# A change to a kernel

A Trainium2 kernel in raw Bass. Each change is traced through the code before it is run; then its result is given, and at the end why.

## The inputs

From the reference program:

~~~python
D_MODEL = 1024
BATCH = 1
SEQ = 512
DEPTH = 1
DEC_BATCH = 8
DEC_SEQ = 1
PAST_LEN = 4096
PAGE_SIZE = 128
D_MIX = D_MODEL
D_NSA = D_MIX // 2
D_CONV = D_MIX - D_NSA
HEAD_DIM = 64
N_HEADS = D_NSA // HEAD_DIM
N_KV = 2
GQ = N_HEADS // N_KV
CONV_W = 3
CMP_STRIDE = 16
CMP_RATIO = 2
CMP_LEN = CMP_STRIDE * CMP_RATIO
CMP_HIDDEN = 2 * HEAD_DIM
SLC_LEN = 64
N_SELECT = 16
WINDOW = 512
WIN_QBLOCK = 128
SLC_QBLOCK = 32
N_BUCKETS = 32
MAX_DISTANCE = 128
N_GROUPS = 4
N_EXP = 8
TOP_K = 2
D_FF = 256
ALPHA = (2 * DEPTH) ** 0.25
BETA = (8 * DEPTH) ** -0.25
NEG = -1e30
FORCE = 1e6
N_IN = D_NSA + 6 * N_KV * HEAD_DIM + 3 * N_HEADS + 3 * D_CONV
kernel_name = 'hymba_conv_nsa_hmoe_decode_step'
~~~

The reference program's inputs, by name, type and shape:

~~~text
x_prompt: float32 [1, 512, 1024]
x_sample: float32 [8, 1, 1024]
cache_kv: float32 [1, 320, 128, 4, 2, 64]
page_table: int32 [8, 32]
cache_win: float32 [1, 8, 512, 2, 2, 64]
state_conv: float32 [1, 8, 2, 512]
w_in: float32 [1, 1024, 2840]
conv_w: float32 [1, 3, 512]
pe_k: float32 [1, 32, 64]
pe_v: float32 [1, 32, 64]
w_ck1: float32 [1, 32, 64, 128]
w_ck2: float32 [1, 128, 64]
w_cv1: float32 [1, 32, 64, 128]
w_cv2: float32 [1, 128, 64]
g_nsa: float32 [1, 512]
g_conv: float32 [1, 512]
w_out: float32 [1, 1024, 1024]
ln1_g: float32 [1, 1024]
ln1_b: float32 [1, 1024]
w_rg: float32 [1, 1024, 4]
b_rg: float32 [1, 4]
w_re: float32 [1, 1024, 32]
b_re: float32 [1, 32]
w_eg: float32 [1, 4, 8, 1024, 256]
w_eu: float32 [1, 4, 8, 1024, 256]
w_ed: float32 [1, 4, 8, 256, 1024]
ln2_g: float32 [1, 1024]
ln2_b: float32 [1, 1024]
rel_bias: float32 [32, 8]
~~~

## The kernel

This version passes the check below. Parts that the changes do not touch are left out, as marked.

~~~python
from contextlib import ExitStack
import math
import numpy as np
import concourse.bass as bass
from concourse import mybir
F32 = mybir.dt.float32
I32 = mybir.dt.int32
U32 = mybir.dt.uint32
ACT = mybir.ActivationFunctionType
ALU = mybir.AluOpType
AX = mybir.AxisListType.X
ds = bass.ds
P = 128
D = 1024
KT = D // P
SEQ, DB = 512, 8
TOK = SEQ + DB
HALF = TOK // 2
QT = SEQ // P
TT = QT + 1
HD, NKV, GQ = 64, 2, 4
NH = NKV * GQ
DG = NH * HD
# ... lines 24 to 31 left out
NCMP = CHUNKS - 1
PCH = SEQ // STRIDE
PCMP = PCH - 1
# ... lines 35 to 40 left out
NEG = -1e30
# ... lines 42 to 48 left out
CAP = 96
# ... lines 50 to 52 left out
O_KV = DG
# ... lines 54 to 96 left out
    at, out = 0, {}
# ... lines 98 to 103 left out
class Own:
    def __init__(self, engine, sem):
        self.engine, self.sem, self.n, self.turn = engine, sem, 0, None
    def did(self, instruction):
        instruction.then_inc(self.sem, 1)
        self.n += 1
    def settle(self):
        self.engine.wait_ge(self.sem, self.n if self.turn is None else self.turn + self.n)
    def enter(self, turn, per):
        self.turn, self.start, self.per = turn * per, self.n, per
# ... lines 114 to 121 left out
def project(nc, ctx, io, psum, long, mid):
    def sb(name, shape, dt=F32):
        return ctx.enter_context(nc.sbuf_tensor(name, shape, dt))
    def sem(name):
        return ctx.enter_context(nc.semaphore(name))
# ... lines 127 to 133 left out
    rows_in = sb("rows_in", [16, DG])
# ... lines 135 to 147 left out
    def cA(name, rows=P):
        at, full = io.where[name]
        return hA[0:rows, at:at + full.shape[1]]
    def c0(name, rows=P):
        return long.c0(name, rows)
    ident = c0("ident")
# ... lines 154 to 177 left out
    def _(sp):
        for t in range(QT):
            sp.dma_start(xin[:, t, :], io.x_prompt[0, t * P:(t + 1) * P, :]).then_inc(x_loaded, 16)
        sp.dma_start(xin[0:DB, QT, :], io.x_sample.rearrange("b s d -> (b s) d")).then_inc(x_loaded, 16)
        for c in range(2):
            for g in range(NKV):
                for i in range(2):
                    col = g * GQ * HD + (2 * c + i) * HD
                    sp.dma_start(wring[:, c, :, i * P + g * HD:i * P + (g + 1) * HD],
                                 w_in[:, :, col:col + HD]).then_inc(w_loaded[c], 16)
        sp.dma_start(wgate[:, :, :], w_in[:, :, O_GATE:O_GATE + GATES]).then_inc(gate_w_loaded, 16)
        for c in range(2):
            sp.wait_ge(mtile, 2 * c + 2)
            col = O_KV + 3 * c * P
            sp.dma_start(wring[:, c, :, :], w_in[:, :, col:col + 3 * P]).then_inc(w_loaded[c], 16)
# ... lines 193 to 207 left out
        sp.dma_start(io.new_kv_sample, long.kvtok[0:DB, QT, 0:4 * KVW]).then_inc(stores, 16)
        sp.dma_start(io.fresh, long.kvtok[0:DB, QT, :]).then_inc(stores, 16)
        sp.dma_start(io.new_win_sample[:, WIN - 1, :], long.kvtok[0:DB, QT, 4 * KVW:]).then_inc(stores, 16)
# ... lines 211 to 213 left out
        sp.wait_ge(stores, 16 * (2 * QT + 6 + DB + 1))
    @block.scalar
    def _(act):
        act.dma_start(long.consts[:, :], io.c0).then_inc(consts_loaded, 16)
        act.dma_start(hA[:, :], io.cA).then_inc(consts_loaded, 16)
        act.dma_start(rows_in[:, :], io.state_conv.rearrange("b j c -> (b j) c")).then_inc(small_loaded, 16)
# ... lines 220 to 238 left out
        for m in range(11):
# ... lines 240 to 243 left out
            elif m < 10:
                act.copy(kvT[:, m - 4, 0:HALF], src).then_inc(mt_act, 1)
# ... lines 246 to 249 left out
        for t in range(TT):
            n = P if t < QT else DB
            act.wait_ge(kvt_made, 2 * t + 1)
            act.copy(long.kvtok[0:n, t, 0:4 * P], psum[0:n, 6, :]).then_inc(kvt_act, 1)
        act.wait_ge(mt_dve, 10)
        for i in range(2):
            for g in range(NKV):
                for par in range(2):
                    src = kvT[g * HD:(g + 1) * HD, i, 0:SEQ].rearrange(
                        "p (c j q) -> p q j c", q=2, j=JP)[:, par]
                    act.copy(mid.xTp[par * HD:(par + 1) * HD, 2 * i + g, :, :], src).then_inc(relaid, 1)
        act.wait_ge(relaid, 8)
        with act.Fori(0, CT) as ct:
            for h in range(2):
# ... lines 264 to 266 left out
                act.copy(chT[:, h * HALF:(h + 1) * HALF], psum[:, 4 + h, 0:HALF]).then_inc(mt_act, 1)
    @block.tensor
    def _(pe):
# ... lines 270 to 338 left out
        for t in range(TT):
# ... lines 340 to 349 left out
            pe.transpose(psum[0:n, 7, 2 * P:2 * P + GATES], gateT[:, t * P:t * P + n],
                         ident[0:GATES, 0:GATES]).then_inc(kvt_made, 1)
# ... lines 352 to 369 left out
    def _(dve):
        own = Own(dve, own_dve)
# ... lines 372 to 380 left out
        def small_tables():
# ... lines 382 to 392 left out
            dve.tensor_tensor(mid.idx[:, :, :],
                              mid.pages[:, :].unsqueeze(2).to_broadcast([P, 16, 16]),
                              cA("cidx").unsqueeze(1).to_broadcast([P, 16, 16]), ALU.add).then_inc(misc_dve, 1)
# ... lines 396 to 422 left out
        for t in range(TT):
# ... lines 424 to 426 left out
            dve.tensor_copy(long.gates[0:n, t, :], psum[0:n, 7, 2 * P:2 * P + GATES]).then_inc(kvt_dve, 1)
# ... lines 428 to 434 left out
        dve.sem_inc(mt_cc, 1)
        dve.sem_inc(mt_cb, 1)
        with dve.Fori(0, CT) as ct:
# ... lines 438 to 456 left out
            dve.tensor_copy(ukeep[:, ds(ct, 1), :], u[:, SEQ:SEQ + 10].unsqueeze(1)).then_inc(u_made, 1)
# ... lines 458 to 471 left out
def compress(nc, ctx, io, psum, long, mid):
    def sb(name, shape, dt=F32):
        return ctx.enter_context(nc.sbuf_tensor(name, shape, dt))
    def sem(name):
        return ctx.enter_context(nc.semaphore(name))
    w1 = sb("w1", [P, 2, NJ, P])
    w2 = sb("w2", [P, 2, HD])
    cT = sb("cT", [P, 2, NKV, JP, CHUNKS])
# ... lines 480 to 488 left out
    st = sb("st", [NH, 2, 4])
    pT = sb("pT", [P, 2, 4 * NH])
    ident = long.c0("ident")
# ... lines 492 to 520 left out
        (use for use in TICKET if use[2] == (0 if use[0] == "c" else 1)), key=TICKET.get))}
    @block.sync
    def _(sp):
# ... lines 524 to 528 left out
        def window(b, u, landed):
            sp.dma_start(wraw[:, u, :, :].rearrange("p t c -> p (t c)"),
                         io.cache_win[ds(b, 1)].rearrange("b (p t) c -> (b p) (t c)", t=4)
                         ).then_inc(win_loaded[u], 16)
            sp.wait_ge(win_loaded[u], landed)
            sp.dma_start(wraw[0:1, u, 0, :], io.fresh[ds(b, 1), 4 * KVW:]).then_inc(win_new[u], 16)
# ... lines 535 to 550 left out
    def _(pe):
# ... lines 552 to 558 left out
        def transposes(b, unit, fills):
# ... lines 560 to 563 left out
            for f in fills:
                done = b * 8 + 4 * unit + f // 2
                pe.wait_ge(c_act if f % 2 else c_dve, (done if unit == 0 and f < 2 else done - 1) + 1)
                for j in range(2):
                    for h in range(2):
                        last = pe.transpose(psum[:, f % 4, j * CHUNKS + h * P:j * CHUNKS + (h + 1) * P],
                                            mid.raw[:, 2 * u + h, 2 * f + j, n * KVW:(n + 1) * KVW], ident)
# ... lines 571 to 595 left out
        def use(b, kind, u, i):
# ... lines 597 to 599 left out
            if kind == "w" and i == 0:
                pe.wait_ge(win_loaded[u], b * 8 + 16)
                pe.wait_ge(win_new[u], b * 8 + 16)
                for n in range(4):
                    last = pe.transpose(psum[:, 7, n * P:(n + 1) * P], wraw[:, u, n, 0:KVW], ident)
# ... lines 605 to 610 left out
            elif (kind, i) in (("w", 2), ("c", 1)):
                pe.wait_ge(prob_made, b * 2 + SOFT[kind, u] + 1)
                for n in range(4 if kind == "w" else 2):
                    m = NCMP - P if kind == "c" and n == 1 else P
                    last = pe.matmul(psum[0:m, 7, n * NH:(n + 1) * NH], sc[:, x, n * P:n * P + m],
                                     ident[0:NH, 0:NH], start=True, stop=True)
            elif kind == "w":
                for g in range(NKV):
                    for n in range(4):
                        last = pe.matmul(psum[0:HD, 7, g * GQ:(g + 1) * GQ],
                                         wraw[:, u, n, KVW + g * HD:KVW + (g + 1) * HD],
                                         pT[:, 1, n * NH + g * GQ:n * NH + (g + 1) * GQ], start=n == 0, stop=n == 3)
            else:
                pe.wait_ge(o_dve, b * 2 + 2 * u + 3)
                for g in range(NKV):
                    for n in range(2):
                        m = P if n == 0 else NCMP - P
                        last = pe.matmul(psum[0:HD, 7, g * GQ:(g + 1) * GQ], vc[0:m, n, g * HD:(g + 1) * HD],
                                         pT[0:m, 0, n * NH + g * GQ:n * NH + (g + 1) * GQ], start=n == 0, stop=n == 1)
# ... lines 630 to 644 left out
        for n in range(4):
            for r in range(2):
                for j in range(JP):
                    last = pe.matmul(psum[:, 4, n * 32:n * 32 + PCMP], w1[:, n // 2, r * JP + j, :],
                                     mid.xTp[:, n, j, r:r + PCMP], start=r + j == 0, stop=r + j == JP)
        last.then_inc(h_made, 1)
        pe.wait_ge(h_act, 4 * DB + 1)
        for g in range(NKV):
            pe.matmul(psum[g * HD:(g + 1) * HD, 6, 0:PCMP], w2[:, 0, :], hid[:, 0, g * 32:g * 32 + PCMP],
                      start=True, stop=True)
            last = pe.matmul(psum[0:PCMP, 6, P + g * HD:P + (g + 1) * HD], hid[:, 0, 64 + g * 32:64 + g * 32 + PCMP],
# ... lines 656 to 658 left out
    def _(act):
        act.wait_ge(bias_read, 1)
        def rows_in(b, unit, fills):
            for f in fills:
                act.wait_ge(c_made, b * 16 + 8 * unit + f + 1)
                for g in range(NKV):
                    for j in range(2):
                        last = act.copy(cT[j * HD:(j + 1) * HD, unit % 2, g, f, :],
                                        psum[g * HD:(g + 1) * HD, f % 4, j * CHUNKS:(j + 1) * CHUNKS])
                last.then_inc(c_act, 1)
        act.sem_inc(c_act, 1)
        with act.Fori(0, DB // 2) as pair:
            b = pair * 2
            rows_in(b, 0, range(1, JP, 2))
            for s in range(8):
                if s < 6:
                    rows_in(b, s // 2 + 1, range(4 * (s % 2) + 1, 4 * (s % 2) + 4, 2))
                act.wait_ge(h_made, b * 4 + s + 1)
                n = s % 4 // 2
                act.activation(hid[:, s % 2, 0:NCMP], psum[:, 4 + s % 2, 0:NCMP], ACT.Gelu_apprx_tanh,
                               bias=cbias[:, n:n + 1]).then_inc(h_act, 1)
                for kind, u, i in PLAN[s] + (PLAN[8] if s == 7 else []):
                    if (kind, i) in (("c", 0), ("w", 1)):
# ... lines 682 to 684 left out
                        act.activation(ex[:, x, 0:m], sc[:, x, 0:m], ACT.Exp, bias=st[:, x, 0:1],
                                       accum_out=st[:, x, 1:2]).then_inc(exp_made, 1)
        act.wait_ge(h_made, 4 * DB + 1)
        own = Own(act, own_act)
        own.did(act.activation(hid[:, 0, 0:64].rearrange("p (g c) -> p g c", c=32)[:, :, 0:PCMP],
                               psum[:, 4, 0:64].rearrange("p (g c) -> p g c", c=32)[:, :, 0:PCMP],
                               ACT.Gelu_apprx_tanh, bias=cbias[:, 0:1]))
        act.activation(hid[:, 0, 64:128].rearrange("p (g c) -> p g c", c=32)[:, :, 0:PCMP],
                       psum[:, 4, 64:128].rearrange("p (g c) -> p g c", c=32)[:, :, 0:PCMP],
                       ACT.Gelu_apprx_tanh, bias=cbias[:, 1:2]).then_inc(h_act, 1)
    @block.vector
    def _(dve):
        own = Own(dve, own_dve)
        dve.wait_ge(bias_made, 1)
        dve.tensor_copy(cbias[:, :], psum[:, 7, 0:2]).then_inc(bias_read, 1)
        def rows_in(b, unit, fills):
            for f in fills:
                dve.wait_ge(c_made, b * 16 + 8 * unit + f + 1)
                for g in range(NKV):
                    for j in range(2):
                        last = dve.tensor_copy(cT[j * HD:(j + 1) * HD, unit % 2, g, f, :],
                                               psum[g * HD:(g + 1) * HD, f % 4, j * CHUNKS:(j + 1) * CHUNKS])
                last.then_inc(c_dve, 1)
# ... lines 708 to 716 left out
        def use(b, kind, u, i):
# ... lines 718 to 721 left out
            elif (kind, i) in (("c", 0), ("w", 1)):
                m = NCMP if kind == "c" else WIN
                bias = long.b_cs[:, 0:NCMP] if kind == "c" else long.b_win[:, :]
                n = b * 2 + SOFT[kind, u] + 1
                dve.tensor_tensor(sc[:, x, 0:m], psum[0:NH, 7, 0:m], bias, ALU.add).then_inc(b_dve, 1)
                dve.wait_ge(b_dve, b * USES + TICKET[kind, u, i] + 2)
                dve.tensor_reduce(st[:, x, 0:1], sc[:, x, 0:m], AX, ALU.max, negate=True).then_inc(neg_max, 1)
                dve.wait_ge(exp_made, n)
                own.did(dve.reciprocal(st[:, x, 2:3], st[:, x, 1:2]))
                own.settle()
                dve.tensor_scalar(sc[:, x, 0:m], ex[:, x, 0:m], st[:, x, 2:3], None, ALU.mult).then_inc(prob_made, 1)
            elif (kind, i) == ("w", 2):
                dve.tensor_copy(pT[:, 1, 0:4 * NH], psum[:, 7, 0:4 * NH]).then_inc(b_dve, 1)
            elif (kind, i) == ("c", 1):
# ... lines 736 to 738 left out
                own.settle()
                for n in range(2):
                    m = P if n == 0 else NCMP - P
                    own.did(dve.tensor_reduce(long.pgT[0:m, n, ds(b * 2 + 2 * u, 2)],
                                              pT[0:m, 0, n * NH:(n + 1) * NH].rearrange("p (g r) -> p g r", g=NKV),
                                              AX, ALU.add))
            else:
                dve.tensor_copy(long.oT[:, x, ds(b * 8 + 8 * u, 8)], psum[0:HD, 7, 0:NH]).then_inc(b_dve, 1)
        dve.sem_inc(c_dve, 1)
        dve.sem_inc(o_dve, 1)
        dve.sem_inc(b_dve, 1)
        with dve.Fori(0, DB // 2) as pair:
            b = pair * 2
            own.enter(pair, 12)
            rows_in(b, 0, range(0, JP, 2))
            for u in range(2):
                dve.tensor_copy(q8[:, u, :], long.q8[:, ds(b + u, 1), :].rearrange("p a h -> p (a h)")
                                ).then_inc(q_staged, 1)
            for s in range(8):
                if s < 6:
                    rows_in(b, s // 2 + 1, range(4 * (s % 2), 4 * (s % 2) + 4, 2))
# ... lines 760 to 768 left out
        own.did(dve.tensor_copy(long.kcp[:, :], psum[:, 6, 0:PCMP]))
        own.did(dve.tensor_copy(long.vcp[:, :], psum[0:PCMP, 6, P:2 * P]))
def select(nc, ctx, io, psum, long):
    def sb(name, shape, dt=F32):
        return ctx.enter_context(nc.sbuf_tensor(name, shape, dt))
    def sem(name):
        return ctx.enter_context(nc.semaphore(name))
    R = DB * NKV
# ... lines 777 to 779 left out
    at = sb("at", [R, 2, 8], U32)
# ... lines 781 to 786 left out
    row = sb("row", [R, 16])
# ... lines 788 to 794 left out
    made, read = sem("s_made"), sem("s_read")
# ... lines 796 to 803 left out
    def _(pe):
# ... lines 805 to 812 left out
        pe.transpose(psum[0:16, 2, 0:R], row[:, :], c0("ident", R)[:, 0:R])
# ... lines 814 to 824 left out
    def _(dve):
        own = Own(dve, own_dve)
        def then(instruction):
            own.did(instruction)
            own.settle()
# ... lines 830 to 835 left out
        then(dve.match_replace(rest_[:, :], top[:, 0, :], imp[:, :], NEG))
# ... lines 837 to 849 left out
        then(dve.tensor_tensor(hot[:, :, :], c0("iota", R)[:, 0:PAGES].unsqueeze(1).to_broadcast([R, 16, PAGES]),
                               page[:, :].unsqueeze(2).to_broadcast([R, 16, PAGES]), ALU.is_equal))
        dve.wait_ge(made, 2)
        then(dve.tensor_copy(tabs[:, :], psum[0:R, 1, 0:PAGES]))
        then(dve.tensor_tensor(hot[:, :, :], hot[:, :, :],
                               tabs[:, :].unsqueeze(1).to_broadcast([R, 16, PAGES]), ALU.mult))
        then(dve.tensor_reduce(row[:, :], hot[:, :, :], AX, ALU.add))
# ... lines 857 to 866 left out
                                  spread[:, :].rearrange("p (j r) -> p j r", r=R),
                                  c0("pos64"), None, ALU.add))
def attend(nc, ctx, io, psum, long):
    def sb(name, shape, dt=F32):
        return ctx.enter_context(nc.sbuf_tensor(name, shape, dt))
    def sem(name):
        return ctx.enter_context(nc.semaphore(name))
    ITEMS = NKV * QT
    RING = 4
    skew = sb("skew", [P, NH, HW])
    qs = sb("qs", [P, SEQ])
    bs = sb("bs", [P, NKV, 2 * P])
# ... lines 879 to 890 stand in the diff
    pT = sb("pT_d", [P, 2, 8 * NH])
    ss = sb("ss_d", [NH, 2, 4])
    ident = long.c0("ident")
# ... lines 894 to 900 stand in the diff
    fresh_in = [sem(f"sel_fresh{s}") for s in range(RING)]
    staged = sem("sel_staged")
    k_made, k_act, k_dve = sem("k_made"), sem("k_act"), sem("k_dve")
    q_staged = sem("sel_q")
    y_made, y_biased, y_max, y_exp, y_prob = sem("y_made"), sem("y_biased"), sem("y_max"), sem("y_exp"), sem("y_prob")
    p_made, p_read = sem("p_made"), sem("p_read")
    v_made, v_read = sem("v_made"), sem("v_read")
    g_made, g_read = sem("g_made"), sem("g_read")
    own_dve, own_act = sem("own_dve_d"), sem("own_act_d")
    block = ctx.enter_context(nc.Block())
    def item(n):
        return n // QT, n % QT, P * (n % QT + 1)
    @block.sync
    def _(sp):
        hankel = bass.AP(io.vhan.tensor, 0, [[1, P], [HCOLS, NH], [1, HW]])
        sp.dma_start(skew[:, :, :], hankel).then_inc(skew_loaded, 16)
        for b in range(RING):
            for g in range(NKV):
                sp.dma_start(sel[SLC:SLC + 1, b, g, 7, :], io.fresh[b:b + 1, 2 * KVW:4 * KVW]).then_inc(fresh_in[b], 16)
        for b in range(RING, DB):
            sp.wait_ge(v_made, b - RING + 2)
            for g in range(NKV):
# ... lines 923 to 925 left out
    def _(pool):
        with pool.Fori(0, DB // RING) as four:
            for s in range(RING):
                pool.wait_ge(v_made, four * (s + 1) + 1)
                pool.tensor_copy(sel_stage[:, s, :], long.sel_idx[:, ds(four * 2 * RING + 2 * s, 2), :].rearrange(
# ... lines 931 to 933 left out
                for g in range(NKV):
                    for j in range(8):
                        m = P if j < 7 else SLC
                        pool.indirect_dma_start(
                            sel[0:m, s, g, j, :], None, io.cache_rows,
                            bass.IndirectOffsetOnAxis(ap=sel_stage[0:m, s, g * 8 + j:g * 8 + j + 1], axis=0)
                        ).then_inc(gathered[s], 16)
    @block.tensor
    def _(pe):
        pe.sem_inc(v_made, 1)
        pe.sem_inc(o_made, 1)
        def scores(r, n):
# ... lines 946 to 986 stand in the diff
            pe.wait_ge(gathered[s % RING], 256 * (b // RING + 1))
            pe.wait_ge(fresh_in[s % RING], 32 * (b // RING + 1))
            for g in range(NKV):
                for h in range(2):
                    k = 2 * b + g
                    if k >= 2:
                        pe.wait_ge(k_act if h else k_dve, k - 1)
                    for j in range(4):
                        m = P if 4 * h + j < 7 else SLC + 1
                        last = pe.transpose(psum[:, 2 * h + g, j * P:j * P + m],
                                            sel[0:m, s % RING, g, 4 * h + j, 0:KVW], ident[0:m, 0:m])
# ... lines 998 to 1007 left out
        def sample_values(b):
# ... lines 1009 to 1011 left out
            for j in range(8):
                m = P if j < 7 else SLC + 1
                last = pe.transpose(psum[0:m, 6, j * NH:(j + 1) * NH], sc[:, b % 2, j * P:j * P + m], ident[0:NH, 0:NH])
# ... lines 1015 to 1018 left out
            for g in range(NKV):
                for j in range(8):
                    m = P if j < 7 else SLC + 1
                    last = pe.matmul(psum[0:HD, 7, g * GQ:(g + 1) * GQ],
                                     sel[0:m, b % RING, g, j, KVW + g * HD:KVW + (g + 1) * HD],
                                     pT[0:m, b % 2, j * NH + g * GQ:j * NH + (g + 1) * GQ], start=j == 0, stop=j == 7)
            last.then_inc(v_made, 1)
        pe.wait_ge(o_read, GQ * ITEMS + 1)
        for b in range(DB + 1):
            if b < DB:
                keys(b, b)
                sample_scores(b)
            if b:
                sample_values(b - 1)
        pe.wait_ge(v_read, DB)
        for x in range(3):
            for h in range(NH):
                last = pe.transpose(psum[0:DB, x, h * HD:(h + 1) * HD], long.oT[:, x, h::NH], ident[0:HD, 0:HD])
        last.then_inc(g_made, 1)
    @block.scalar
    def _(act):
        def exps(r, n):
# ... lines 1041 to 1050 stand in the diff
            act.copy(prT[:, n % 2, 0, 0:w], psum[:, 5, 0:w]).then_inc(t_act, 1)
# ... lines 1052 to 1062 stand in the diff
                    rows = slice(g * HD, (g + 1) * HD)
                    act.wait_ge(k_made, 4 * b + 2 * g + 2)
                    act.copy(ksT[rows, b % 2, 512:SELK], psum[rows, 2 + g, 0:SELK - 512]).then_inc(k_act, 1)
                act.wait_ge(y_max, b + 1)
                act.activation(sc[:, b % 2, 0:SELK], sc[:, b % 2, 0:SELK], ACT.Exp, bias=ss[:, b % 2, 0:1],
                               accum_out=ss[:, b % 2, 1:2]).then_inc(y_exp, 1)
    @block.vector
    def _(dve):
        own = Own(dve, own_dve)
# ... lines 1072 to 1121 stand in the diff
                own.did(dve.tensor_copy(bs[:, g, ::-1], head[:, 384:640]))
                for t in range(QT):
# ... lines 1124 to 1131 stand in the diff
                    biases(r, n + 2)
                merge(r, n)
        own.leave(GQ)
        for b in range(DB + 1):
            if b < DB:
                dve.tensor_copy(q8[:, b % 2, :], long.q8[:, b, :]).then_inc(q_staged, 1)
                for g in range(NKV):
                    rows = slice(g * HD, (g + 1) * HD)
                    dve.wait_ge(k_made, 4 * b + 2 * g + 1)
                    dve.tensor_copy(ksT[rows, b % 2, 0:512], psum[rows, g, :]).then_inc(k_dve, 1)
                dve.wait_ge(y_made, b + 1)
                s = sc[:, b % 2, :]
                own.did(dve.tensor_tensor(
                    s[:, 0:1024].rearrange("p (k n) -> p k n", n=SLC),
                    long.flag62[:, b, :].unsqueeze(2).to_broadcast([NH, 16, SLC]),
                    long.b_cs[:, NCMP + SLC:NCMP + 2 * SLC].unsqueeze(1).to_broadcast([NH, 16, SLC]), ALU.mult))
                own.settle()
                own.did(dve.tensor_copy(s[:, 14 * SLC:15 * SLC], long.b_cs[:, NCMP:NCMP + SLC]))
                own.did(dve.tensor_copy(s[:, SELK - 1:SELK], long.b_cs[:, NCMP + 2 * SLC:NCMP + 2 * SLC + 1]))
                own.settle()
# ... lines 1152 to 1154 left out
                own.settle()
                dve.wait_ge(y_biased, b + 1)
                dve.tensor_reduce(ss[:, b % 2, 0:1], s[:, 0:SELK], AX, ALU.max, negate=True).then_inc(y_max, 1)
                dve.wait_ge(y_exp, b + 1)
                own.did(dve.reciprocal(ss[:, b % 2, 2:3], ss[:, b % 2, 1:2]))
                own.settle()
# ... lines 1161 to 1169 left out
        out = long.otok[0:DB, QT, :].rearrange("p (h d) -> p h d", d=HD)
        gates = long.gates[0:DB, QT, :].rearrange("p (h x) -> p h x", x=3)
        tmp = qs[0:DB, :].rearrange("p (h d) -> p h d", d=HD)
        for x, gate in enumerate((0, 2, 1)):
            own.did(dve.tensor_tensor(out if x == 0 else tmp, psum[0:DB, x, :].rearrange("p (h d) -> p h d", d=HD),
                                      gates[:, :, gate:gate + 1].to_broadcast([DB, NH, HD]), ALU.mult))
            own.settle()
            if x:
                own.did(dve.tensor_tensor(out, out, tmp, ALU.add))
                own.settle()
def mix(nc, ctx, io, psum, long):
    def sb(name, shape, dt=F32):
        return ctx.enter_context(nc.sbuf_tensor(name + "_mix", shape, dt))
    def sem(name):
        return ctx.enter_context(nc.semaphore(name + "_mix"))
# ... lines 1185 to 1206 left out
    at_e = sb("at", [P, TT, 8], U32)
# ... lines 1208 to 1210 left out
    both = sb("both", [P, TT, EX])
# ... lines 1212 to 1227 left out
    ident = long.c0("ident")
    consts = sb("consts", [P, io.cE.shape[1]])
    def c_e(name):
        at, full = io.where[name]
# ... lines 1232 to 1252 left out
    def rows(t):
        return P if t < QT else DB
    @block.sync
    def _(sp):
        for t in range(TT):
            src = io.x_prompt[0, t * P:(t + 1) * P, :] if t < QT else io.x_sample[:, 0, :]
# ... lines 1259 to 1279 left out
    def _(pe):
        def turn(t):
# ... lines 1282 to 1284 left out
            for k in range(CT):
                last = pe.transpose(psum[:, 4, k * P:k * P + m], long.otok[0:m, t, k * P:(k + 1) * P], ident[0:m, 0:m])
# ... lines 1287 to 1295 left out
        def transpose_x1(t):
# ... lines 1297 to 1301 left out
            for k in range(KT):
                last = pe.transpose(psum[:, 6 + k // 4, (k % 4) * P:(k % 4) * P + m], xa[0:m, t, k::KT],
                                    ident[0:m, 0:m])
# ... lines 1305 to 1319 left out
        def rank(t):
# ... lines 1321 to 1326 left out
            if t == QT:
# ... lines 1328 to 1368 left out
    def _(act):
        def squares(t):
            m = rows(t)
            return act.activation(junk[0:m, t, :], long.otok[0:m, t, :], ACT.Square, accum_out=rms[0:m, t, 0:1])
# ... lines 1373 to 1383 left out
        for t in range(TT):
# ... lines 1385 to 1388 left out
            act.activation(xa[0:m, t, :], xa[0:m, t, :], ACT.Identity, bias=mv[0:m, t, 3:4],
# ... lines 1390 to 1393 left out
            act.copy(xT[:, 0:4, 0:m], psum[:, 6, :].rearrange("p (k n) -> p k n", n=P)[:, :, 0:m]).then_inc(xt_act, 1)
        act.wait_ge(exp_asked, 1)
        act.activation(ex[:, :, :], ex[:, :, :], ACT.Exp).then_inc(exp_made, 1)
    @block.vector
    def _(dve):
        own = Own(dve, own_dve)
        def then(instruction):
            own.did(instruction)
            own.settle()
        def gains(half, n):
            return long.gains[:, half * CT:(half + 1) * CT].unsqueeze(2).to_broadcast([P, CT, n])
# ... lines 1405 to 1417 left out
        def route(t):
# ... lines 1419 to 1427 left out
            then(dve.tensor_tensor(mul_le[0:m, :, :],
                                   log[0:m, t, NG:LOG].rearrange("p (g e) -> p e g", e=NE),
                                   hot_g[0:m, :].unsqueeze(1).to_broadcast([m, NE, NG]), ALU.mult))
            then(dve.tensor_reduce(le[0:m, t, :], mul_le[0:m, :, :], AX, ALU.add))
# ... lines 1432 to 1434 left out
            then(dve.scalar_tensor_tensor(pick[0:m, t, 1:3], pick[0:m, t, 0:1].to_broadcast([m, 2]), float(NE),
                                          pick[0:m, t, 1:3], ALU.mult, ALU.add))
            then(dve.tensor_tensor(hot[0:m, t, :, :], iota[0:m, 0:EX].unsqueeze(1).to_broadcast([m, 2, EX]),
                                   pick[0:m, t, 1:3].unsqueeze(2).to_broadcast([m, 2, EX]), ALU.is_equal))
# ... lines 1439 to 1443 left out
        def ranked(t):
            m = rows(t)
            dve.wait_ge(rank_made, t + 1)
            if t == QT:
                own.did(dve.tensor_copy(count[:, 0:EX], psum[0:1, 5, 2 * LOG:2 * LOG + EX]))
            dve.tensor_tensor(ranks[0:m, t, :, :], hot[0:m, t, :, :],
                              psum[0:m, 5, LOG:LOG + EX].unsqueeze(1).to_broadcast([m, 2, EX]),
                              ALU.mult).then_inc(rank_read, 1)
        own.did(dve.memset(rms[:, :, :], 1.0 * DG))
        for part in (log, top_g, top_e, pick, hot, both, ranks):
            last = dve.memset(part[:, QT:TT], 0.0)
            own.did(last)
        then(dve.memset(lg8[:, :, :], NEG))
# ... lines 1457 to 1463 left out
        own.did(dve.tensor_copy(rms[:, 0:QT, 1:2], psum[:, 5, 0:QT].unsqueeze(2)))
        dve.tensor_copy(rms[0:DB, QT, 1:2], psum[0:DB, 5, QT:TT]).then_inc(ssq_read, 1)
# ... lines 1466 to 1469 left out
        then(dve.reciprocal(rms[:, :, :], rms[:, :, :]))
        for t in range(TT):
# ... lines 1472 to 1486 left out
            own.settle()
# ... lines 1488 to 1492 left out
            then(dve.reciprocal(mv[0:m, t, 2:3], mv[0:m, t, 2:3]))
# ... lines 1494 to 1508 left out
        own.did(dve.tensor_reduce(place[:, 0, :, :], ranks[:, :, :, :], AX, ALU.add))
        own.settle()
        then(dve.tensor_tensor(over[:, :, :], rank_.unsqueeze(2).to_broadcast([P, 2 * TT, PASSES - 1]),
                               steps[:, :].unsqueeze(1).to_broadcast([P, 2 * TT, PASSES - 1]), ALU.is_ge))
        then(dve.tensor_reduce(pass_, over[:, :, :], AX, ALU.add))
        own.did(dve.scalar_tensor_tensor(pos, pass_, -float(CAP), rank_, ALU.mult, ALU.add))
        own.did(dve.scalar_tensor_tensor(place[:, 3, :, :], place[:, 1, :, :], float(EX), expert, ALU.mult, ALU.add))
        own.settle()
# ... lines 1517 to 1521 left out
        own.settle()
        dve.tensor_tensor(hot_pos[:, :, :], iota[:, 0:CAP].unsqueeze(1).to_broadcast([P, 2 * TT, CAP]),
                          pos.unsqueeze(2).to_broadcast([P, 2 * TT, CAP]), ALU.is_equal).then_inc(slot_hot, 1)
        then(dve.tensor_reduce(count[:, EX:EX + 1], count[:, 0:EX], AX, ALU.max))
        then(dve.tensor_scalar(count[:, EX + 2:EX + 1 + PASSES], steps[0:1, :], count[:, EX:EX + 1], None, ALU.is_lt))
        then(dve.tensor_reduce(count[:, EX + 1:EX + 2], count[:, EX + 2:EX + 1 + PASSES], AX, ALU.add))
        own.did(dve.tensor_scalar(long.passes[:, 0:1], count[:, EX + 1:EX + 2], 1.0, None, ALU.add))
        own.did(dve.tensor_scalar(long.passes[:, 1:2], count[:, EX + 1:EX + 2], 1.0, float(EX // 4), ALU.add, ALU.mult))
        own.did(dve.tensor_tensor(ex[:, :, 0:NG], log[:, :, 0:NG], top_g[:, :, 0:1].to_broadcast([P, TT, NG]),
# ... lines 1531 to 1536 left out
        own.settle()
# ... lines 1538 to 1542 left out
        own.did(dve.tensor_reduce(share[:, :, 0:1], ex[:, :, 0:NG], AX, ALU.add))
        own.did(dve.tensor_scalar(share[:, :, 1:2], ex[:, :, NG:NG + 1], 1.0, None, ALU.add))
        own.settle()
        then(dve.tensor_tensor(share[:, :, 0:1], share[:, :, 0:1], share[:, :, 1:2], ALU.mult))
        then(dve.reciprocal(long.weights[:, :, 0:1], share[:, :, 0:1]))
        then(dve.tensor_tensor(long.weights[:, :, 1:2], long.weights[:, :, 0:1], ex[:, :, NG:NG + 1], ALU.mult))
def experts(nc, io, psum, long):
    with ExitStack() as ctx:
        def sb(name, shape, dt=F32):
            return ctx.enter_context(nc.sbuf_tensor(name + "_exp", shape, dt))
        def sem(name):
            return ctx.enter_context(nc.semaphore(name + "_exp"))
# ... lines 1555 to 1569 left out
        ident = long.c0("ident")[0:CAP, 0:CAP]
# ... lines 1571 to 1597 left out
        def _(pool):
# ... lines 1599 to 1605 left out
            pool.sem_inc(y_free, 1)
# ... lines 1607 to 1610 left out
            with pool.Fori(0, turns) as turn:
                for u in range(RING):
                    s = (u + 3) % RING
                    pool.wait_ge(t_made[s], turn + (u + 3) // RING + 1)
                    pool.tensor_copy(stage[:, s:s + 1], long.table[:, ds(turn * RING + u + 3, 1)]).then_inc(staged, 1)
# ... lines 1616 to 1619 left out
                    pool.tensor_copy(to[:, u:u + 1], long.dest[:, ds(n, 1)]).then_inc(to_staged, 1)
# ... lines 1621 to 1631 left out
        def _(pe):
            turns = pe.value_load(long.passes[0:1, 1:2], min_val=TURNS, max_val=PASSES * TURNS)
            def turned(s, fills, before):
# ... lines 1635 to 1637 left out
                for k in range(KT):
                    bank, col = k // 4, (k % 4) * CAP
                    last = pe.matmul(psum[:, bank, col:col + CAP], x[:, s, k::KT], ident, start=True, stop=True)
                last.then_inc(t_made[s], 1)
            for s in range(RING):
                pe.sem_inc(y_made[s], 1)
                pe.sem_inc(t_made[s], 1)
# ... lines 1645 to 1671 left out
        def _(act):
            turns = act.value_load(long.passes[0:1, 1:2], min_val=TURNS, max_val=PASSES * TURNS)
            def rows_in():
                act.copy(xT[:, 0:KT // 2, :].rearrange("p k n -> p (k n)"), psum[:, 0, 0:half]).then_inc(xt_act, 1)
            act.sem_inc(y_act, 1)
            act.wait_ge(t_made[0], 2)
            rows_in()
            with act.Fori(0, turns) as turn:
                for s in range(RING):
# ... lines 1681 to 1687 left out
                    act.copy(y[:, s, 0:512], psum[0:CAP, 6, :]).then_inc(y_act, 1)
        @block.vector
        def _(dve):
            turns = dve.value_load(long.passes[0:1, 1:2], min_val=TURNS, max_val=PASSES * TURNS)
            def rows_in():
                dve.tensor_copy(xT[:, KT // 2:KT, :].rearrange("p k n -> p (k n)"), psum[:, 1, 0:half]
                                ).then_inc(xt_dve, 1)
            dve.sem_inc(y_dve, 1)
# ... lines 1696 to 1712 left out
        def sb(name, shape, dt=F32):
            return ctx.enter_context(nc.sbuf_tensor(name + "_fin", shape, dt))
        def sem(name):
            return ctx.enter_context(nc.semaphore(name + "_fin"))
# ... lines 1717 to 1760 left out
            def then(instruction):
                own.did(instruction)
                own.settle()
# ... lines 1764 to 1789 left out
    def sb(stack, name, shape, dt=F32):
        return stack.enter_context(nc.sbuf_tensor(name, shape, dt))
    with attention:
        long.otok = sb(attention, "otok", [P, TT, DG])
        long.sel_idx = sb(attention, "sel_idx", [P, DB * NKV, 8], I32)
        long.flag62 = sb(attention, "flag62", [NH, DB, 16])
# ... lines 1796 to 1815 left out
        def sb(stack, name, shape, dt=F32):
            return stack.enter_context(nc.sbuf_tensor(name, shape, dt))
        psum = whole.enter_context(nc.psum_tensor("psum", [P, 8, 512], F32))
        long, mid = Store(), Store()
        long.consts = sb(whole, "consts", [P, io.c0.shape[1]])
        long.zT = sb(whole, "zT", [P, CT, TOK])
        long.gains = sb(whole, "gains", [P, 2 * CT])
        long.gates = sb(whole, "gates", [P, TT, GATES])
        long.table = sb(whole, "table", [CAP, SLOTS + 3], I32)
        long.dest = sb(whole, "dest", [CAP, SLOTS], I32)
        long.weights = sb(whole, "weights", [P, TT, 2])
        long.passes = sb(whole, "passes", [1, 2], I32)
        def c0(name, rows=P):
            at, full = io.where[name]
            return long.consts[0:rows, at:at + full.shape[1]]
        long.c0 = c0
        with ExitStack() as attention:
            long.qT = sb(attention, "qT", [P, GQ, TOK])
            long.kT = sb(attention, "kT", [P, 2, TOK])
# ... lines 1835 to 1840 left out
            long.kcp = sb(attention, "kcp", [P, PCMP])
            long.vcp = sb(attention, "vcp", [PCMP, KVW])
# ... lines 1843 to 1882 left out
        at = 0
# ... lines 1884 to 1941 left out
~~~

## The check

Each version is built for the chip and then run in the instruction-level simulator with its race detector on. The run must end, and the outputs must be finite and agree with the reference within bounds. A version can fail by a data race, a semaphore race, a deadlock, NaN or inf, wrong values, a read of memory that it has not written, or a refusal by the build. The simulator fills memory that was never written with NaN and refuses most reads of bytes that still belong to an earlier tile.

## Change 1, to the kernel above

~~~diff
--- before.py
+++ after.py
@@ -879,12 +879,14 @@
     bc = sb("bc", [P, NKV, QT, PCMP])
     pr = sb("pr", [P, 2, 2, SEQ])
     prT = sb("prT", [P, 2, 2, SEQ])
-    pc = sb("pc", [P, 2, 32])
-    pcT = sb("pcT", [PCMP, 2, P])
-    st = sb("st_p", [P, 4, 4, 4])
+    pc = sb("pc", [P, ITEMS, 32])
+    pcT = sb("pcT", [PCMP, ITEMS, P])
+    cst = sb("st_c", [P, 4, ITEMS])
+    st = sb("st_p", [P, 4, 2, 4])
     sel = sb("sel", [P, RING, NKV, 8, 2 * KVW])
     sel_stage = sb("sel_stage", [P, RING, NKV * 8], I32)
     apart = sb("apart_d", [P, 1])
+    part = sb("part_d", [P, 2, HD])
     ksT = sb("ksT", [P, 2, 1024])
     q8 = sb("q8_d", [P, 2, NH])
     sc = sb("sc_d", [NH, 2, 1024])
@@ -894,7 +896,8 @@
     skew_loaded = sem("skew_loaded")
     staged_q, staged_b = sem("staged_q"), sem("staged_b")
     s_made, s_max, s_exp = sem("s_scores"), sem("s_max"), sem("s_exp")
-    c_biased = sem("c_biased")
+    cs_made, cs_shifted, cs_exp, cs_prob = sem("cs_made"), sem("cs_shifted"), sem("cs_exp"), sem("cs_prob")
+    ct_made, ct_act, ct_dve = sem("ct_made"), sem("ct_act"), sem("ct_dve")
     t_made, t_act, t_dve = sem("t_made"), sem("t_act"), sem("t_dve")
     o_made, o_read = sem("o_made_d"), sem("o_read_d")
     gathered = [sem(f"sel_gathered{s}") for s in range(RING)]
@@ -946,41 +949,61 @@
             g, t, w = item(n)
             rows = slice(g * HD, (g + 1) * HD)
             for x in range(2):
-                pe.matmul(psum[:, 2 * (n % 2) + x, 0:w], qs[rows, t * P:(t + 1) * P], long.kT[rows, x, 0:w],
-                          start=True, stop=True)
-            pe.matmul(psum[:, 4, 0:PCMP], qs[rows, t * P:(t + 1) * P], long.kcp[rows, :],
-                      start=True, stop=True).then_inc(s_made, 1)
+                last = pe.matmul(psum[:, 2 * (n % 2) + x, 0:w], qs[rows, t * P:(t + 1) * P],
+                                 long.kT[rows, x, 0:w], start=True, stop=True)
+            last.then_inc(s_made, 1)
+        def compressed_scores(r):
+            for n in range(ITEMS):
+                g, t, w = item(n)
+                rows = slice(g * HD, (g + 1) * HD)
+                last = pe.matmul(psum[:, 4, n * 32:n * 32 + PCMP], qs[rows, t * P:(t + 1) * P], long.kcp[rows, :],
+                                 start=True, stop=True)
+            last.then_inc(cs_made, 1)
+        def compressed_transposes(r):
+            pe.wait_ge(cs_prob, r + 1)
+            for n in range(ITEMS):
+                last = pe.matmul(psum[0:PCMP, 4 + n // QT, (n % QT) * P:(n % QT + 1) * P], pc[:, n, 0:PCMP], ident,
+                                 start=True, stop=True)
+            last.then_inc(ct_made, 1)
         def transposes(r, n):
             g, t, w = item(n)
+            if n == 0:
+                pe.wait_ge(ct_act, r + 1)
             pe.wait_ge(s_exp, r * ITEMS + n + 1)
-            pe.wait_ge(c_biased, r * ITEMS + min(n + 2, ITEMS))
-            pe.matmul(psum[0:PCMP, 4, P:2 * P], pc[:, n % 2, 0:PCMP], ident, start=True, stop=True)
             for x in range(2):
                 for k in range(t + 1):
-                    last = pe.transpose(psum[:, 5 + x, k * P:(k + 1) * P], pr[:, n % 2, x, k * P:(k + 1) * P], ident)
+                    out, p = psum[:, 5 + x, k * P:(k + 1) * P], pr[:, n % 2, x, k * P:(k + 1) * P]
+                    if x == 0 and k == 0:
+                        last = pe.matmul(out, p, ident, start=True, stop=True)
+                    else:
+                        last = pe.transpose(out, p, ident)
             last.then_inc(t_made, 1)
         def values(r, n):
             g, t, w = item(n)
+            if n == 0:
+                pe.wait_ge(ct_dve, r + 1)
             pe.wait_ge(t_act, r * ITEMS + n + 1)
-            pe.wait_ge(t_dve, r * ITEMS + n + 2)
-            pe.wait_ge(o_read, r * ITEMS + n + 1)
+            pe.wait_ge(t_dve, r * ITEMS + n + 1)
+            if n:
+                pe.wait_ge(o_read, r * ITEMS + n)
+            bank = 4 if n % 2 else 7
             for x in range(2):
                 col = (3 + 2 * x) * KVW + g * HD
                 for k in range(t + 1):
-                    pe.matmul(psum[:, 7, x * HD:(x + 1) * HD], prT[:, n % 2, x, k * P:(k + 1) * P],
+                    pe.matmul(psum[:, bank, x * HD:(x + 1) * HD], prT[:, n % 2, x, k * P:(k + 1) * P],
                               long.kvtok[:, k, col:col + HD], start=k == 0, stop=k == t)
-            pe.matmul(psum[:, 7, 2 * HD:3 * HD], pcT[:, n % 2, :], long.vcp[:, g * HD:(g + 1) * HD],
+            pe.matmul(psum[:, bank, 2 * HD:3 * HD], pcT[:, n, :], long.vcp[:, g * HD:(g + 1) * HD],
                       start=True, stop=True).then_inc(o_made, 1)
         with pe.Fori(0, GQ) as r:
             pe.wait_ge(staged_q, r + 1)
-            pe.wait_ge(t_dve, r * ITEMS + 1)
+            pe.wait_ge(o_read, r * ITEMS + 1)
+            compressed_scores(r)
             scores(r, 0)
-            pe.wait_ge(c_biased, r * ITEMS + 1)
             scores(r, 1)
+            compressed_transposes(r)
             for n in range(ITEMS):
                 transposes(r, n)
                 if n + 2 < ITEMS:
-                    pe.wait_ge(t_dve, r * ITEMS + n + 2)
                     scores(r, n + 2)
                 values(r, n)
         def keys(b, s):
@@ -1041,10 +1064,9 @@
             g, t, w = item(n)
             act.wait_ge(s_max, r * ITEMS + n + 1)
             for x in range(2):
-                act.activation(pr[:, n % 2, x, 0:w], psum[:, 2 * (n % 2) + x, 0:w], ACT.Exp,
-                               bias=st[:, n % 4, x, 0:1], accum_out=st[:, n % 4, x, 1:2])
-            act.activation(pc[:, n % 2, 0:PCMP], pc[:, n % 2, 0:PCMP], ACT.Exp,
-                           bias=st[:, n % 4, 2, 0:1], accum_out=st[:, n % 4, 2, 1:2]).then_inc(s_exp, 1)
+                last = act.activation(pr[:, n % 2, x, 0:w], psum[:, 2 * (n % 2) + x, 0:w], ACT.Exp,
+                                      bias=st[:, n % 4, x, 0:1], accum_out=st[:, n % 4, x, 1:2])
+            last.then_inc(s_exp, 1)
         def rows_in(r, n):
             g, t, w = item(n)
             act.wait_ge(t_made, r * ITEMS + n + 1)
@@ -1052,11 +1074,15 @@
         with act.Fori(0, GQ) as r:
             act.wait_ge(o_made, r * ITEMS + 1)
             act.copy(qs[:, :], long.qT[:, ds(r, 1), 0:SEQ].rearrange("p a n -> p (a n)")).then_inc(staged_q, 1)
+            act.wait_ge(cs_shifted, r + 1)
+            act.activation(pc[:, :, 0:PCMP], pc[:, :, 0:PCMP], ACT.Exp).then_inc(cs_exp, 1)
             exps(r, 0)
+            act.wait_ge(ct_made, r + 1)
+            act.copy(pcT[:, QT:ITEMS, :].rearrange("p n q -> p (n q)"), psum[0:PCMP, 5, :]).then_inc(ct_act, 1)
             for n in range(ITEMS):
-                rows_in(r, n)
                 if n + 1 < ITEMS:
                     exps(r, n + 1)
+                rows_in(r, n)
         for b in range(DB + 1):
             if b < DB:
                 for g in range(NKV):
@@ -1072,50 +1098,62 @@
         dve.sem_inc(o_read, 1)
         dve.sem_inc(t_dve, 1)
         dve.wait_ge(skew_loaded, 16)
+        def compressed_shift(r):
+            dve.wait_ge(cs_made, r + 1)
+            c = pc[:, :, 0:PCMP]
+            then(dve.tensor_tensor(c, psum[:, 4, 0:ITEMS * 32].rearrange("p (n c) -> p n c", c=32)[:, :, 0:PCMP],
+                                   bc[:, :, :, :].rearrange("p g t c -> p (g t) c"), ALU.add))
+            then(dve.tensor_reduce(cst[:, 0, :], c, AX, ALU.max, negate=True))
+            then(dve.tensor_scalar(cst[:, 0, :], cst[:, 0, :], -0.1 * NEG, None, ALU.min))
+            dve.tensor_tensor(c, c, cst[:, 0, :].unsqueeze(2).to_broadcast([P, ITEMS, PCMP]), ALU.add
+                              ).then_inc(cs_shifted, 1)
+        def compressed_weights(r):
+            c = pc[:, :, 0:PCMP]
+            dve.wait_ge(cs_exp, r + 1)
+            then(dve.tensor_reduce(cst[:, 1, :], c, AX, ALU.add))
+            then(dve.tensor_scalar(cst[:, 1, :], cst[:, 1, :], 0.5, None, ALU.max))
+            then(dve.reciprocal(cst[:, 2, :], cst[:, 1, :]))
+            for g in range(NKV):
+                own.did(dve.tensor_tensor(cst[:, 3, g * QT:(g + 1) * QT].unsqueeze(2),
+                                          cst[:, 2, g * QT:(g + 1) * QT].unsqueeze(2),
+                                          long.gates[:, 0:QT, ds(r * 3 + g * GQ * 3, 1)], ALU.mult))
+            own.settle()
+            dve.tensor_tensor(c, c, cst[:, 3, :].unsqueeze(2).to_broadcast([P, ITEMS, PCMP]), ALU.mult
+                              ).then_inc(cs_prob, 1)
+        def compressed_in(r):
+            dve.wait_ge(ct_made, r + 1)
+            dve.tensor_copy(pcT[:, 0:QT, :].rearrange("p n q -> p (n q)"), psum[0:PCMP, 4, :]).then_inc(ct_dve, 1)
         def biases(r, n):
             g, t, w = item(n)
-            s, k = r * ITEMS + n, n % 4
-            dve.wait_ge(s_made, s + 1)
-            dve.tensor_tensor(pc[:, n % 2, 0:PCMP], psum[:, 4, 0:PCMP], bc[:, g, t, :], ALU.add).then_inc(c_biased, 1)
+            banks = psum[:, 2 * (n % 2):2 * (n % 2) + 2, :]
+            dve.wait_ge(s_made, r * ITEMS + n + 1)
             v = min(w, 2 * P)
-            for x in range(2):
-                bank = psum[:, 2 * (n % 2) + x, w - v:w]
-                own.did(dve.tensor_tensor(bank, bank, bs[:, g, 2 * P - v:2 * P], ALU.add))
-            own.settle()
-            dve.wait_ge(c_biased, s + 1)
-            for x in range(2):
-                own.did(dve.tensor_reduce(st[:, k, x, 0:1], psum[:, 2 * (n % 2) + x, 0:w], AX, ALU.max, negate=True))
-            own.did(dve.tensor_reduce(st[:, k, 2, 2:3], pc[:, n % 2, 0:PCMP], AX, ALU.max, negate=True))
-            own.settle()
-            dve.tensor_scalar(st[:, k, 2, 0:1], st[:, k, 2, 2:3], -0.1 * NEG, None, ALU.min).then_inc(s_max, 1)
+            then(dve.tensor_tensor(banks[:, :, w - v:w], banks[:, :, w - v:w],
+                                   bs[:, g, 2 * P - v:2 * P].unsqueeze(1).to_broadcast([P, 2, v]), ALU.add))
+            dve.tensor_reduce(st[:, n % 4, :, 0:1], banks[:, :, 0:w], AX, ALU.max, negate=True).then_inc(s_max, 1)
         def rows_in(r, n):
             g, t, w = item(n)
             dve.wait_ge(t_made, r * ITEMS + n + 1)
-            own.did(dve.tensor_copy(pcT[:, n % 2, :], psum[0:PCMP, 4, P:2 * P]))
             dve.tensor_copy(prT[:, n % 2, 1, 0:w], psum[:, 6, 0:w]).then_inc(t_dve, 1)
         def merge(r, n):
             g, t, w = item(n)
             s, k = r * ITEMS + n, n % 4
             dve.wait_ge(s_exp, s + 1)
-            own.did(dve.tensor_scalar(st[:, k, 0:3, 2:3], st[:, k, 0:3, 1:2], 0.5, None, ALU.max))
-            own.settle()
-            own.did(dve.reciprocal(st[:, k, 0:3, 3:4], st[:, k, 0:3, 2:3]))
-            own.settle()
-            col = r * 3 + g * GQ * 3
-            own.did(dve.tensor_tensor(st[:, k, 0:2, 2:3], st[:, k, 0:2, 3:4],
-                                      long.gates[:, t, ds(col + 1, 2)].unsqueeze(2), ALU.mult))
-            own.did(dve.tensor_tensor(st[:, k, 2, 2:3], st[:, k, 2, 3:4], long.gates[:, t, ds(col, 1)], ALU.mult))
-            own.settle()
+            then(dve.reciprocal(st[:, k, :, 3:4], st[:, k, :, 1:2]))
+            then(dve.tensor_tensor(st[:, k, :, 2:3], st[:, k, :, 3:4],
+                                   long.gates[:, t, ds(r * 3 + g * GQ * 3 + 1, 2)].unsqueeze(2), ALU.mult))
             dve.wait_ge(o_made, s + 2)
             out = long.otok[:, t, ds(r * HD + g * GQ * HD, HD)]
-            own.did(dve.tensor_scalar(out, psum[:, 7, 0:HD], st[:, k, 0, 2:3], None, ALU.mult))
+            bank = psum[:, 4 if n % 2 else 7, :]
+            then(dve.tensor_scalar(part[:, 0, :], bank[:, 0:HD], st[:, k, 0, 2:3], None, ALU.mult))
+            then(dve.scalar_tensor_tensor(part[:, 1, :], bank[:, HD:2 * HD], st[:, k, 1, 2:3], part[:, 0, :],
+                                          ALU.mult, ALU.add))
+            dve.tensor_tensor(out, bank[:, 2 * HD:3 * HD], part[:, 1, :], ALU.add).then_inc(o_read, 1)
+        def then(instruction):
+            own.did(instruction)
             own.settle()
-            own.did(dve.scalar_tensor_tensor(out, psum[:, 7, HD:2 * HD], st[:, k, 1, 2:3], out, ALU.mult, ALU.add))
-            own.settle()
-            dve.scalar_tensor_tensor(out, psum[:, 7, 2 * HD:3 * HD], st[:, k, 2, 2:3], out,
-                                     ALU.mult, ALU.add).then_inc(o_read, 1)
         with dve.Fori(0, GQ) as r:
-            own.enter(r, NKV * (1 + QT) + ITEMS * (2 + 3 + 1 + 4 + 2))
+            own.enter(r, NKV * (1 + QT) + 3 + 5 + ITEMS * (1 + 4))
             dve.wait_ge(o_read, r * ITEMS + 1)
             for g in range(NKV):
                 head = skew[:, ds(r + g * GQ, 1), :].rearrange("p a y -> p (a y)")
@@ -1124,8 +1162,11 @@
                     first = 480 + P * t
                     own.did(dve.tensor_copy(bc[:, g, t, ::-1], head[:, first - 16 * (PCMP - 1):first + 1:16]))
             own.settle()
+            compressed_shift(r)
             biases(r, 0)
+            compressed_weights(r)
             biases(r, 1)
+            compressed_in(r)
             for n in range(ITEMS):
                 rows_in(r, n)
                 if n + 2 < ITEMS:
~~~

### Trace

1. Hunks in order.
 - Buffers: `pc` and `pcT` go from two slots to ITEMS = 8; `cst` [P,4,8] and `part` [P,2,64] are new; `st` goes from [P,4,4,4] to [P,4,2,4].
 - Semaphores: `c_biased` goes; `cs_made`, `cs_shifted`, `cs_exp`, `cs_prob`, `ct_made`, `ct_act`, `ct_dve` arrive.
 - PE: compressed scores for all eight items go to bank 4, once per r. Their transposes go to banks 4 and 5. `values` alternates banks 7 and 4, and its waits on `t_dve` and `o_read` change. The `t_dve` waits before `scores` go.
 - ACT: one Exp over all of `pc`, one copy of bank 5 into `pcT`, and `exps(n+1)` now precedes `rows_in(n)`.
 - DVE: `compressed_shift`, `compressed_weights` and `compressed_in` are new. `biases` and `merge` are rewritten. The `own.enter` count changes, and calls are added to the loop.

2. Space. `pc` grows by 6·32·4 = 768 bytes per partition, `pcT` by 6·128·4 = 3072, `cst` adds 128, `part` adds 512, and `st` shrinks by 128. The net is 4352 bytes. The total cannot be formed because other allocations are left out. There is no sign of a refusal.

3. Own count. Constants are NKV = 2, QT = 4. Head copies make 2·(1+4) = 10. `compressed_shift` has three `then`, and `compressed_weights` has three `then` plus two `own.did`, which is 5. Each `biases` has one `then`, and each `merge` has four. The sum is 10+3+5+8·5 = 58, and `NKV * (1 + QT) + 3 + 5 + ITEMS * (1 + 4)` is 58. `biases` runs for 0, 1 and n+2 with n = 0..5, eight times. The count agrees. `then` is defined after the functions that use it but before the loop that calls them, which Python allows.

4. Is bank 4 free for `compressed_scores(r)`? Its last reader is `merge(r-1, 7)`. `o_read` starts at 1 by `dve.sem_inc(o_read, 1)` and gains 8 per r, so `pe.wait_ge(o_read, r * ITEMS + 1)` covers all earlier merges. The eight groups use disjoint 32-column strips and none accumulates across matmuls. `first_mm` clears bits and not data, as the Trainium skill's PSUM page says, so the strips survive.

5. Compressed chain, r = 0. DVE waits `cs_made` ≥ 1, adds bank 4 and `bc` into `pc`, takes the maximum, and raises `cs_shifted`. ACT exponentiates in place and raises `cs_exp`. DVE runs `biases(0)`, then `compressed_weights`, which raises `cs_prob`. PE has issued scores 0 and 1 and waits there, then overwrites bank 4 columns 0:512 and bank 5. The DVE read of bank 4 precedes `cs_prob`, so that overwrite is ordered. For bank 5, ACT's last `rows_in(r-1,7)` was awaited through `t_act` in `values(r-1,7)`.

6. Deadlock in that chain? ACT's order is qs copy, `cs_shifted`, Exp, `exps(0)`, `ct_made`, copy. `exps(0)` needs `s_max` 1 from `biases(0)`, which DVE runs before `compressed_weights`; `ct_made` needs `cs_prob`. DVE then runs `biases(1)` on scores already issued and `compressed_in` on `ct_made`. Every wait points to something earlier issued, so there is no cycle.

7. Score banks. `scores(r, n+2)` writes banks 2·(n%2) and the next one. `transposes(n)` just before waits `s_exp` ≥ 8r+n+1, so `exps(n)` has read them. The removed `t_dve` wait there is not needed for these banks.

8. `values` and the DVE half of `prT`. The writer is `dve.tensor_copy(prT[:, n % 2, 1, 0:w], psum[:, 6, 0:w]).then_inc(t_dve, 1)`. The reader waits `pe.wait_ge(t_dve, r * ITEMS + n + 1)`; before it was `+ n + 2`. Does `t_dve` still start at 1? The context of the vector hunk keeps `dve.sem_inc(t_dve, 1)` unchanged. So after the start `t_dve` is 1; after `rows_in(0,0)` it is 2; after `rows_in(r,n)` it is 8r+n+2.
 - r=0, n=0: the wait is for 1, met by the initial increment alone.
 - r=0, n=3: the wait is for 4, met by `rows_in(0,2)`.
 - r=3, n=7: the wait is for 32, met by `rows_in(3,6)`, the value after item 7 being 33.
 Every trip waits for the previous item's copy.

9. Does another wait put `rows_in(n)` on DVE ahead of `values(n)`? `t_act` 8r+n+1 is ACT's copy of bank 5 into `prT[..., 0, ...]` only. `o_read` 8r+n is satisfied after `merge(n-2)`, which precedes DVE's `rows_in(n-1)`. `ct_dve` at n = 0 is raised by `compressed_in`, which precedes `rows_in(0)` on DVE. `s_exp` n+1 comes through `biases(n)`, which DVE runs after `rows_in(n-2)`. None covers it. At r=0, n=0, DVE's copy starts on `t_made` ≥ 1, while PE goes on to `scores(2)` and the matmuls that read `prT[:, 0, 1, 0:128]`. The write and the read are unordered.

10. The same shortfall reaches bank 6. `transposes(n)` writes `psum[:, 6, ...]`, and DVE's `rows_in(n-1)` reads that bank. Formerly `values(n-1)` waited for that read. Now it waits `t_dve` ≥ 8r+n, which is `rows_in(n-2)`. `transposes(n)` itself waits only `s_exp`, and `ct_act` at n = 0. So PE may write bank 6 while VectorE reads it, a pairing that the PSUM page lists as a collision.

11. Output banks. `values(1)` writes bank 4, last read by `compressed_in` and covered by `ct_dve` at n = 0. `values(2)` writes bank 7 with `o_read` ≥ 8r+2, which is `merge(0)`. `merge` waits `o_made` s+2, and PE's initial increment makes that exactly `values(n)`. These hold.

12. Operand rules. `banks` with a [P,2,v] broadcast has one PSUM input; `part` arithmetic has one PSUM operand each; writes to PSUM are F32. `cst` slots are written before they are read, each with a settle. `part` slot 1 is reused only after later settled DVE instructions. `pr` for `exps(n+1)` is freed by `transposes(n-1)`, since `s_made` for n+1 follows it on PE. Nothing else fails here.

13. Weighing. The wait on `t_dve` is one short on every item because the initial increment stayed. The first unordered pair is at r = 0, n = 0 on `prT`, followed by the bank 6 overwrite at n = 1. On some schedules the early read could also meet unwritten memory or return old probabilities, but the missing order exists on every schedule and the race detector is on. The forecast is a data race, with NaN or an unwritten read as the lesser possibility.

Verdict before the run: it fails with a data race (chance of passing: 3 in 100).

### Result

The version failed with a data race.

~~~text
PsumBankConflict: PSUM bank conflict (core 0): PE WRITE(psum) and the earlier PE WRITE(psum) both use PSUM bank 4, partitions 0-31, and nothing orders them: the earlier instruction is PE instruction #1854 and engine PE is only synchronized with PE instructions through #1850. PSUM collision: two Tensor Engine matmuls from different row tiles (stationary operands at SBUF partitions 0 and 64, tiling mode 64x128) write the same PSUM bank quadrant (partitions 0-127 and 0-127) without ordering. The PE array runs different row tiles of one tiling mode concurrently; on trn2 this is NRT error 1004 (PSUM_COLLISION) at 4 or more fp32 columns per matmul and silently wrong sums at 1-2 columns.
Prior Instruction I-2971 :  PE Matmult out=[dt.float32@psum_set+2144:[[4096, 128], [1, 31]]] in=[dt.float32@kcp_set:[[31, 64], [1, 31]], dt.float32@qs_set+384:[[512, 64], [1, 128]]] start_tensor_calc=True stop_tensor_calc=True tile_size=(64, 128) tile_position=(0, 0) 
Current Instruction I-2972 :  PE Matmult out=[dt.float32@psum_set+2176:[[4096, 128], [1, 31]]] in=[dt.float32@kcp_set+1984:[[31, 64], [1, 31]], dt.float32@qs_set+32768:[[512, 64], [1, 128]]] start_tensor_calc=True stop_tensor_calc=True tile_size=(64, 128) tile_position=(64, 0) 
~~~

## Trying a fix

The message names two matmuls of `compressed_scores`. The earlier, PE #1854, writes offset 2144 = 4·512 + 3·32: item 3, g = 0, operands from partition 0. The current one writes 2176, item 4, g = 1: 1984 = 64·31 in `kcp`, hence partition 64. The change put all eight items in bank 4 with no wait at the switch from g = 0 to g = 1. Step 4's disjoint strips do not help, because a collision goes by bank and quadrant. PE must wait for item 3's completion before item 4. Counting `cs_made` once per g supplies this and keeps the layout; DVE then waits for both. Separately, steps 8 to 10 are right: `values` waits one `t_dve` too few, so that count is mended too.

~~~diff
--- before.py
+++ after.py
@@ -957,4 +957,7 @@
                 g, t, w = item(n)
                 rows = slice(g * HD, (g + 1) * HD)
+                if n == QT:
+                    last.then_inc(cs_made, 1)
+                    pe.wait_ge(cs_made, r * 2 + 1)
                 last = pe.matmul(psum[:, 4, n * 32:n * 32 + PCMP], qs[rows, t * P:(t + 1) * P], long.kcp[rows, :],
                                  start=True, stop=True)
@@ -984,5 +987,5 @@
                 pe.wait_ge(ct_dve, r + 1)
             pe.wait_ge(t_act, r * ITEMS + n + 1)
-            pe.wait_ge(t_dve, r * ITEMS + n + 1)
+            pe.wait_ge(t_dve, r * ITEMS + n + 2)
             if n:
                 pe.wait_ge(o_read, r * ITEMS + n)
@@ -1100,5 +1103,5 @@
         dve.wait_ge(skew_loaded, 16)
         def compressed_shift(r):
-            dve.wait_ge(cs_made, r + 1)
+            dve.wait_ge(cs_made, r * 2 + 2)
             c = pc[:, :, 0:PCMP]
             then(dve.tensor_tensor(c, psum[:, 4, 0:ITEMS * 32].rearrange("p (n c) -> p n c", c=32)[:, :, 0:PCMP],
~~~

`cs_made` reaches 2r+1 when item 3 completes, which PE awaits, and 2r+2 after item 7, which DVE awaits. `t_dve` is 8r+n+2 after `rows_in(r, n)`, so `values` now follows that copy, as does the next write of bank 6. Neither wait closes a cycle: item 3 needs nothing later, and `rows_in(n)` needs only `transposes(n)`. The own count stays 58 and space is unchanged. The remaining risk is a fault that the first message hid. Chance of passing: 86 in 100.

The patched version passed the check.

The pass confirms that ordering item 3 before item 4 cures the bank 4 conflict; the patched version was not run on a chip. It gives up any overlap of the two groups' matmuls at that switch, once per r, and keeps the batching. The `t_dve` hunk restores the missing count by the code, but no run tested it alone, so the pass does not prove that hunk necessary to the check. The try's "`rows_in(n)` needs only `transposes(n)`" counts only that function's own wait: for n above 0 it also comes after `merge(n-1)` in DVE's order, which waits for `values(n-1)`. PE issues that before `values(n)`, so there is still no cycle.

## Why change 1 failed

The deciding rule is in the Trainium skill's PSUM page, and the message states it too: TensorE writes from different row tiles of one tiling mode into one bank and quadrant have to be ordered by software. The page measured error 1004 at four or more fp32 columns; `PCMP` = 31 columns are written here, so a chip would be expected to report it.

Before the change, `pe.wait_ge(c_biased, ...)` or `pe.wait_ge(t_dve, ...)` put DVE's read of bank 4 between one item's compressed score and the next.

The trace in hindsight. The forecast named the right kind of failure, but by another cause. Step 4 missed the reported pair: it closed bank 4 with "so the strips survive", weighing only accumulation bits and not the row tiles. Step 12's "Nothing else fails here" overlooks the same pair.

Step 13 is false in "The first unordered pair is at r = 0, n = 0 on `prT`": the first reported lies in bank 4, among the compressed scores, before any `values`.

Steps 8 to 10 recount correctly, but the failing run stopped before that second fault could show. The patched version raises the wait in `values` to 8r+n+2, the value that `rows_in(r, n)` leaves, so by the code it lacks the fault.

To carry over. When a change batches small matmuls into one PSUM bank without waits, check the start partition of each stationary operand: different row tiles of one tiling mode, such as those at 0 and 64 here, must not write one bank and quadrant without a wait for the earlier write's completion or an explicit drain, even with disjoint columns.
